# A change to a kernel

A Trainium2 kernel in raw Bass. Each change is traced through the code before it is run; then its result is given, and at the end why.

## The inputs

From the reference program:

~~~python
D_MODEL = 1024
BATCH = 1
SEQ = 1024
DEPTH = 1
CHUNK = 64
Q_BLOCK = 128
RET_HEADS = 4
RET_DK = 128
RET_DV = 256
RET_QK = RET_HEADS * RET_DK
RET_V = RET_HEADS * RET_DV
FOX_HEADS = 8
FOX_DH = 128
FOX_W = FOX_HEADS * FOX_DH
D_FF = (((8 * D_MODEL + 2) // 3 + 255) // 256) * 256
ROPE_THETA = 10000.0
EPS = 1e-6
SPLIT = (RET_QK, RET_QK, RET_V, RET_V, FOX_W, FOX_W, FOX_W, FOX_HEADS, D_MODEL, D_MODEL)
D_IN = 2 * RET_QK + 2 * RET_V + 3 * FOX_W + FOX_HEADS + 2 * D_MODEL
kernel_name = "hybrid_retention_fox_gated_block"
_drawn_inputs = setup_inputs
def setup_inputs(seed: int = 0) -> dict:
    key = jax.random.key(seed)
    ks = jax.random.split(key, 16)
    f32 = jnp.float32
    L, D = DEPTH, D_MODEL
    nrm = lambda k, shape, fan: jax.random.normal(k, shape, f32) * (fan ** -0.5)
    return {
        "x": jax.random.normal(ks[0], (BATCH, SEQ, D), f32),
        "c": jax.random.normal(ks[1], (BATCH, D), f32),
        "ada_w": nrm(ks[2], (L, D, 6 * D), D) * 0.5,
        "ada_b": 0.01 * jax.random.normal(ks[3], (L, 6 * D), f32),
        "norm1_w": 1.0 + 0.01 * jax.random.normal(ks[4], (L, D), f32),
        "w_in": nrm(ks[5], (L, D, D_IN), D),
        "b_f": 1.0 + 3.0 * jax.random.uniform(ks[6], (L, FOX_HEADS), f32),
        "ret_proj": nrm(ks[7], (L, RET_V, D), RET_V),
        "fox_proj": nrm(ks[8], (L, FOX_W, D), FOX_W),
        "w_out": nrm(ks[9], (L, D, D), D),
        "norm2_w": 1.0 + 0.01 * jax.random.normal(ks[10], (L, D), f32),
        "w_gate": nrm(ks[11], (L, D, D_FF), D),
        "w_up": nrm(ks[12], (L, D, D_FF), D),
        "w_down": nrm(ks[13], (L, D_FF, D), D_FF),
        "norm_f_w": 1.0 + 0.01 * jax.random.normal(ks[14], (D,), f32),
    }
def setup_inputs(seed=0):
    import zlib
    import numpy as np
    out = dict(_drawn_inputs(seed))
    spreads = {}
    factors = {'ada_b': 5.68, 'norm1_w': 8.0, 'norm2_w': 8.0, 'norm_f_w': 5.761}
    for name, (base, spread) in spreads.items():
        noise = np.random.default_rng([zlib.crc32(name.encode()), seed]).standard_normal(out[name].shape)
        drawn = base * np.exp(spread * noise) if base else spread * noise
        out[name] = __import__('jax').numpy.asarray(drawn.astype(out[name].dtype))
    for name, factor in factors.items():
        out[name] = (out[name] * factor).astype(out[name].dtype)
    return out
~~~

## The kernel

This version passes the check below. Parts that the changes do not touch are left out, as marked.

~~~python
import concourse.bass as bass
from concourse import mybir
from contextlib import ExitStack
import numpy as np
F32 = mybir.dt.float32
F32R = mybir.dt.float32r
ALU = mybir.AluOpType
ACT = mybir.ActivationFunctionType
P = 128
D = 1024
S = 1024
KT = D // P
TT = S // P
HALF = 512
RH, DK, DV, CHUNK = 4, 128, 256, 64
FH, DH = 8, 128
# ... lines 17 to 36 left out
    half = DK // 2
# ... lines 38 to 57 left out
def hybrid_block(nc, x, c, ada_w, ada_b, norm1_w, w_in, b_f, ret_proj, fox_proj, w_out, norm2_w,
                 w_gate, w_up, w_down, norm_f_w, k_mats, k_rope, k_ret, out):
    ds = bass.ds
    x_v = x[0].rearrange("(n p) d -> p n d", p=P)
    out_v = out[0].rearrange("(n p) d -> p n d", p=P)
    ada_v = ada_w[0]
# ... lines 64 to 75 left out
    with ctx:
        def sb(name, shape, dt=F32, stack=ctx):
            return stack.enter_context(nc.sbuf_tensor("b_" + name, shape, dt))
        def sem(name):
            return ctx.enter_context(nc.semaphore(name))
        def f(ap):
            return ap.bitcast(F32)
        ps = ctx.enter_context(nc.psum_tensor("ps", [P, 8, HALF], F32))
# ... lines 84 to 87 left out
        modT = sb("modT", [P, 48])
        nw = sb("nw", [P, 2, KT])
        amul = sb("amul", [P, KT])
        begun = sb("begun", [P, 3])
        spare = sb("spare", [P, 1])
        cvec = sb("cvec", [P, KT])
        cact = sb("cact", [P, KT])
        bf = sb("bf", [FH, 1])
        stat = sb("stat", [P, 4, TT])
        ones = sb("ones", [P, 1])
# ... lines 98 to 102 left out
        st = ExitStack()
# ... lines 104 to 113 left out
        st = carve(96)
        quad_t = sb("quad_t", [P, 4, HALF], F32, st)
        st.close()
        st = carve(32)
        f2x = sb("f2x", [P, 2, S], F32R, st)
        st.close()
        st = carve(216)
        nfrow = sb("nfrow", [P, D], F32, st)
        st.close()
        st = carve(96)
# ... lines 124 to 137 left out
        st = ExitStack()
# ... lines 139 to 142 left out
        st = carve(40)
# ... lines 144 to 146 left out
        st = carve(152)
# ... lines 148 to 150 left out
        st = carve(96)
# ... lines 152 to 154 left out
        st = carve(64)
        sq_rows = sb("sq_rows", [P, 2, D], F32, st)
        st.close()
        hT = sb("hT", [P, 2, KT, S], F32R)
        w_split = sb("w_split", [P, SLOTS, 2, 1024], F32R)
        w_stage = sb("w_stage", [P, 2, 1024])
        macc = sb("macc", [P, KT, S])
        causal_f = macc[:, 0, 0:P]
        flat = macc[:, :, :].rearrange("p k s -> p (k s)")
        ada_acc2 = flat[:, 0:4096].rearrange("p (a c) -> p a c", a=2)
# ... lines 165 to 171 stand in the diff
        ada_early = [resid0[:, 5:7, :].rearrange("p a c -> p (a c)"), ada_ring[:, 0, :], ada_ring[:, 3, :]]
        st.close()
        st = ExitStack()
# ... lines 175 to 190 left out
        st = ExitStack()
# ... lines 192 to 206 left out
        st = ExitStack()
        resid = sb("resid", [P, TT, D], F32, st)
# ... lines 209 to 214 left out
        grow = sb("grow", [P, D], F32, st)
        st.close()
        s_const = sem("s_const")
        s_identr = sem("s_identr")
        w_loaded = [sem(f"w_loaded{i}") for i in range(2)]
        w_hi = [sem(f"w_hi{i}") for i in range(SLOTS)]
# ... lines 221 to 229 stand in the diff
        s_early = [sem(f"s_early{i}") for i in range(3)]
        s_aload2 = [sem(f"s_aload2{i}") for i in range(2)]
        s_mod = sem("s_mod")
        s_modT = sem("s_modT")
        s_row = sem("s_row")
        s_rowout = sem("s_rowout")
        s_amul = sem("s_amul")
        n_sq, n_ms, n_rt, n_r, n_xn = (sem(f"n_{k}") for k in ("sq", "ms", "rt", "r", "xn"))
        n_tr, n_hi, n_lo = (sem(f"n_{k}") for k in ("tr", "hi", "lo"))
        n_tmp = [sem("n_tmp_dve"), sem("n_tmp_act")]
# ... lines 240 to 242 left out
        r_job, r_sw, r_m, r_chain, r_rot, r_hi, r_qk = (
            sem(f"r_{k}") for k in ("job", "sw", "m", "chain", "rot", "hi", "qk"))
# ... lines 245 to 252 left out
            sem(f"g_{k}") for k in ("job", "z", "abs", "exp", "ln", "scan", "store"))
        a_job, a_qkhi, a_qk, a_v, a_tr, a_vhi, a_vlo = (
            sem(f"a_{k}") for k in ("job", "qkhi", "qk", "v", "tr", "vhi", "vlo"))
# ... lines 256 to 284 left out
        def slot_turn(base, j, it=0, per=0):
            n = base + j
# ... lines 287 to 292 stand in the diff
            return 4 + 5 * p + i
        def snapped(p, i):
# ... lines 295 to 316 left out
        def later_pairs(eng, base, pairs, later):
            if pairs - 1 < 6:
                for p in range(1, pairs):
                    later(p, base + 4 + PAIR_TILES * (p - 1), 0)
                return
            assert (pairs - 1) % 2 == 0
            with eng.Fori(0, (pairs - 1) // 2) as i:
                for q in range(2):
# ... lines 325 to 342 stand in the diff
                if k == 0:
                    sp.wait_ge(s_azero, 1 + ch)
                    sp.dma_start(ada_acc2[0:1, ch - 1, :],
                                 ada_b[0:1, ch * 2048:(ch + 1) * 2048]).then_inc(s_abias, 16)
# ... lines 347 to 353 stand in the diff
                n = base + j
                slot, turn = slot_turn(base, j - 2, it, per)
                if not isinstance(turn, int) or n >= 2:
                    sp.wait_ge(w_ready[slot], turn + 1)
# ... lines 358 to 366 left out
                else:
                    load(retp[ds(h * DV + (j - 6) * P, P), :], T_RET, j, h, RET_TILES, cols=False)
# ... lines 369 to 375 stand in the diff
                retention_load(0, j)
            for n in range(2 * KT):
                later_ada(n)
                if n in (4, 6):
                    retention_load(0, 6 + (n - 4) // 2)
            with sp.Fori(0, RH - 1) as i:
                for j in range(RET_TILES):
# ... lines 383 to 511 left out
        def _(pool):
            pool.memset(ada_acc[:, :], 0.0).then_inc(s_azero, 1)
            def split(base, j, it=0, per=0, scaled=False):
# ... lines 515 to 517 left out
                hi, lo = w_split[:, slot, 0, :], w_split[:, slot, 1, :]
                pool.wait_ge(w_loaded[n % 2], 16 * (it * (per // 2) + n // 2) + 16)
                if scaled:
                    pool.tensor_tensor(src, src, grow[:, :], ALU.mult).then_inc(w_g, 1)
                return slot, turn, src, hi, lo
            def finish(base, j, part):
                slot, turn, src, hi, lo = part
# ... lines 525 to 527 left out
                pool.tensor_scalar(hi, src, 1.0, None, ALU.mult).then_inc(w_hi[slot], 1)
                pool.wait_ge(w_hi[slot], turn + 1)
                pool.tensor_tensor(lo, src, f(hi), ALU.subtract).then_inc(w_ready[slot], 1)
            def tile(base, j, it=0, per=0):
                finish(base, j, split(base, j, it, per))
            def scaled_tile(base, j, count, it=0, per=0):
                part = split(base, j, it, per, scaled=True)
                pool.wait_ge(w_g, count)
                finish(base, j, part)
            for j in range(4):
                tile(T_RET, j)
            pool.wait_ge(n_tr, 16)
            for ch in range(2):
                pool.memset(ada_acc2[:, ch, :], 0.0).then_inc(s_azero, 1)
            for j in range(4, RET_TILES):
                tile(T_RET, j)
# ... lines 544 to 549 left out
            for k in range(KT):
                pool.memset(macc[:, k, :], 0.0).then_inc(s_mzero, 1)
# ... lines 552 to 556 left out
            def pair_splits(base, pairs, sems, scaled_before):
# ... lines 558 to 587 left out
                    pool.wait_ge(sems["lo"], n + half - 1)
# ... lines 589 to 630 left out
            for c in range(len(CHUNKS)):
                n_m = CHUNKS[c][1]
                T1, T2 = dsum[:, 0, 0:n_m], dsum[:, 1, 0:n_m]
                def scale(n, buf, j):
# ... lines 635 to 669 left out
        def _(pe):
            def mm(o, l, r, start, stop):
                return pe.matmul(o, l, r, start=start, stop=stop)
# ... lines 673 to 678 left out
            def blk(t):
                return slice(t * P, (t + 1) * P)
            def job_part(bank, place, half, m0, m1):
                for m in range(m0, m1):
                    k, which = m // 3, m % 3
                    w = w_split[:, place[0], int(which == 2), blk(k)]
                    a = hT[:, int(which == 1), k, half * HALF:(half + 1) * HALF]
                    last = mm(ps[:, bank, :], w, a, m == 0, m == 23)
                return last
            def job_end(last, half, place, s):
                last.then_inc(s if half == 0 else w_used[place[0]], 1)
            def job(bank, place, half, s):
                if half == 0:
                    pe.wait_ge(w_ready[place[0]], place[1] + 1)
                job_end(job_part(bank, place, half, 0, 24), half, place, s)
            def norm_transposes(n, units):
                for u in units:
                    half, k = norm_unit(u)
                    if k == 0:
                        pe.wait_ge(n_xn, TT * n + 4 * half + 4)
                    if u >= 4:
                        pe.wait_ge(n_tmp[u % 2], 8 * n + u // 2 - 1)
# ... lines 701 to 726 stand in the diff
                for b in range(KT, 3 * KT):
                    mm(ps[:, 0, b:b + 1], ada_acc2[:, b // 16, blk(b % 16)], ones[:, :], True, True)
                for r, at in enumerate((0, D)):
                    for q in range(2):
                        last = mm(ps[0:1, 4 + 2 * r + q, :], ones[:, :],
                                  ada_acc2[:, r, at + q * HALF:at + (q + 1) * HALF], True, True)
                last.then_inc(s_mod, 1)
# ... lines 734 to 736 left out
            def ret_head(h, first):
                place = [slot_turn(T_RET, j, h, RET_TILES) for j in range(RET_TILES)]
                following = slot_turn(T_RET, RET_TILES, h, RET_TILES)
                def ret_job(j, half):
                    u = 2 * j + half
                    if u < 2:
                        pe.wait_ge(r_g, h * 4)
                    elif u < 6:
                        pe.wait_ge(r_m, h * 4 + u - 1)
                    elif u < 10:
                        pe.wait_ge(r_v, h * 4 + u - 5)
                    else:
# ... lines 749 to 763 stand in the diff
                    for b in range(4):
                        t = 4 * q + b
                        last = product(ps[:, 2 + q, blk(b)], pair(kst[:, 0], blk(t)), pair(rq2, blk(t)), True, True)
                    last.then_inc(r_sc, 1)
                ret_job(3, 0)
                ret_job(3, 1)
# ... lines 770 to 829 left out
                for u in range(4):
# ... lines 831 to 835 left out
                    for b in range(4):
                        last = pe.transpose(ps[:, 2 + e, blk(b)], ro[:, 4 * q + b, blk(e)], ident)
                    last.then_inc(r_rtr, 1)
                    if u == 1:
                        job_end(job_part(1, place[5], 1, 18, 24), 1, place[5], None)
                if first:
                    later_vectors()
# ... lines 843 to 849 stand in the diff
                for u in range(16):
# ... lines 851 to 853 left out
                    if first and u == 0:
# ... lines 855 to 882 left out
            def fox_head(base, h, more):
# ... lines 884 to 893 left out
                def next_part(m0, m1):
                    if not more:
                        for m in range(m0, m1):
                            half, at = m // 24, m % 24
# ... lines 898 to 905 left out
                    for m in range(m0, m1):
                        j, half, at = m // 48, m // 24 % 2, m % 24
# ... lines 908 to 941 left out
                def p_transposes(n):
# ... lines 943 to 947 left out
                    for t in range(max(4 * g, s), 4 * g + 4):
                        at = (t * (t + 1) // 2 + s) * P
# ... lines 950 to 956 left out
                for n, (g, s) in enumerate(steps):
# ... lines 958 to 964 left out
                    product(ps[:, 6 + g, c0:], pair(fv2[:, :, s], slice(0, DH)),
                            pair(pT2[:, n % 3], slice(c0, HALF)), s == 0, s == 4 * g + 3).then_inc(a_pv, 1)
                slot, turn = p_out
                pe.wait_ge(w_ready[slot], turn + 1)
                for u in range(16):
# ... lines 970 to 974 left out
                    last = product(ps[:, 2 + u % 4, :], pair(w_split[:, slot], blk(k)),
                                   pair(fy2, slice(q * HALF, (q + 1) * HALF)), True, True)
                    last.then_inc(a_pj if u < 15 else w_used[slot], 1)
            with pe.Fori(0, FH - 1) as h:
                fox_head(T_FOX, h, True)
# ... lines 980 to 986 stand in the diff
                        if not (isinstance(i, int) and i == 0 and e == 0):
                            pe.wait_ge(s["ga"] if which == 0 else bread, n - 1)
                        job(2 * which + half, place, half, s["job"])
                def second(i, places):
                    def part(u, e):
                        t, q = u // 2, u % 2
                        slot = places[e][0]
# ... lines 994 to 999 left out
                    pe.wait_ge(s["lo"], 4 * i + 2)
                    pe.wait_ge(w_ready[places[0][0]], places[0][1] + 1)
                    pe.wait_ge(s["acc"], 16 * i + 1)
                    for u in range(4):
                        part(u, 0)
                    pe.wait_ge(s["lo"], 4 * i + 3)
                    pe.wait_ge(w_ready[places[1][0]], places[1][1] + 1)
                    for u in range(4):
                        part(u, 1)
                    for u in range(4, 16):
                        if u == 8:
                            pe.wait_ge(s["lo"], 4 * i + 4)
                        pe.wait_ge(s["acc"], 16 * i + u - 2)
# ... lines 1013 to 1027 stand in the diff
                        for j in range(4):
                            first(j // 2, j % 2, p, place[j])
                        second(p - 1, place[4:6])
                        return
                    first(0, 0, p, place[0])
                    second(p - 1, place[1:3])
                    first(0, 1, p, place[3])
# ... lines 1035 to 1039 left out
            pair_stage(T_WO, KT // 2, pair_sems["o"], pair_sems["o"]["gb"])
# ... lines 1041 to 1049 left out
            def row_transposes(th, d):
                if th == 0:
                    bank = d
# ... lines 1053 to 1057 left out
                else:
                    bank = 4 + d % 4
# ... lines 1060 to 1082 left out
            for p in range(1, FT):
                X, Y, Z = (3 * (p % 2) + i for i in range(3))
                for u in range(Q7):
                    n = Q7 * p + u
                    bank = (X, Y, X, Z, X, Y, X)[u]
# ... lines 1088 to 1130 left out
        def _(act):
            def half_of(buf, half):
                return buf[:, half * HALF:(half + 1) * HALF]
# ... lines 1134 to 1138 left out
            def norm_rows(n, rows, xn, ready=None, scale=True, skip=()):
                for t in range(TT + 2):
                    if t < TT:
                        if ready:
                            ready(t)
                        act.activation(xn[:, t, :], rows[:, t, :], ACT.Square,
                                       accum_out=stat[:, 0, t:t + 1]).then_inc(n_sq, 1)
                    if 0 <= t - 1 < TT:
                        act.wait_ge(n_ms, n * TT + t)
                        act.activation(stat[:, 2, t - 1:t], stat[:, 1, t - 1:t], ACT.Sqrt).then_inc(n_rt, 1)
                    if t >= 2 and scale and t - 2 not in skip:
# ... lines 1150 to 1178 stand in the diff
                    unit_wait(r_job, h * 6 + j + 1, half, place[j])
                def v_copy(j):
                    for half in range(2):
                        ret_wait(j, half)
                        act.activation(half_of(vT[:, j - 2], half), ps[:, half, :], ACT.Copy).then_inc(r_v, 1)
                def gate(e, half):
                    ret_wait(4 + e, half)
                    act.activation(half_of(gT[:, e], half), ps[:, half, :], ACT.Silu).then_inc(r_g, 1)
                def state_hi(b):
# ... lines 1188 to 1190 left out
                    act.activation(state2[:, b % 3, 0, :], state, ACT.Copy).then_inc(r_stahi, 1)
                def out_copy(b):
                    act.wait_ge(r_out, h * 8 + b + 1)
                    act.activation(ro[:, b, :], ps[:, 6 + b % 2, 0:DV], ACT.Copy).then_inc(r_ro, 1)
# ... lines 1195 to 1197 left out
                act.wait_ge(r_const, 32 + h * 16)
                for u in range(4):
# ... lines 1200 to 1206 stand in the diff
                    dst = rq2[:, 0, :] if j == 0 else kst[:, 0, 0, :]
                    act.activation(half_of(dst, half), rm[:, u % 2, :], ACT.Copy).then_inc(r_hi, 1)
                v_copy(2)
                for q in range(2):
                    act.wait_ge(r_st, h * 2 + q + 1)
                    act.activation(half_of(kst[:, 1, 0], q), rm[:, q, :], ACT.Copy).then_inc(r_sthi, 1)
                v_copy(3)
                for q in range(2):
                    act.wait_ge(r_tr, h * 6 + q + 1)
                    act.activation(kd2[:, 0, 4 * q:4 * q + 4, :],
                                   ps[:, 2 + q, :].rearrange("p (b d) -> p b d", d=P), ACT.Copy,
                                   scale=rc[:, P:P + 1]).then_inc(r_trhi, 1)
# ... lines 1219 to 1243 left out
                for u in range(4):
# ... lines 1245 to 1248 left out
                    act.activation(half_of(kst[:, e, 0], q), rm[:, u % 2, :], ACT.Copy).then_inc(r_yhi, 1)
                if first:
# ... lines 1251 to 1257 stand in the diff
            act.wait_ge(r_const, 32 + 16 * RH)
            act.wait_ge(r_acc, 16 * RH)
            act.dma_start(ret_merge, macc[:, :, :].rearrange("p k s -> p (k s)")).then_inc(r_spill, 16)
            place = [slot_turn(T_FF, j) for j in range(3)]
            for half in range(2):
                unit_wait(g_job, 1, half, place[0])
                act.activation(half_of(fz[:, 0], half), ps[0:FH, half, :], ACT.Identity,
                               bias=bf[:, 0:1]).then_inc(g_z, 1)
# ... lines 1266 to 1268 left out
            act.activation(fz[:, 2, :], fz[:, 1, :], ACT.Exp, scale=-1.0).then_inc(g_exp, 1)
            act.wait_ge(g_exp, 1)
            act.activation(fz[:, 1, :], fz[:, 2, :], ACT.Ln, bias=1.0).then_inc(g_ln, 1)
            def qk_hi(n, base_count, job_count, p_of):
                j, half = n // 2, n % 2
                unit_wait(a_job, job_count + j, half, p_of[j])
                act.activation(half_of((fq2, fk2)[j][:, 0], half), ps[:, half, :], ACT.Copy,
                               scale=DH ** -0.5 if j == 0 else 1.0).then_inc(a_qkhi, 1)
# ... lines 1277 to 1282 left out
            def fox_head(base, h, more):
# ... lines 1284 to 1293 left out
                for t in range(TT):
# ... lines 1295 to 1297 left out
                    at = t * (t + 1) // 2 * P
# ... lines 1299 to 1308 left out
                for n, (g, s) in enumerate([(0, s) for s in range(4)] + [(1, s) for s in range(8)]):
# ... lines 1310 to 1313 left out
                    act.activation(pT2[:, n % 3, 0, c0:], ps[:, 4 + n % 2, c0:], ACT.Copy).then_inc(a_pthi, 1)
# ... lines 1315 to 1323 left out
            fox_head(T_FOX, FH - 1, False)
            act.wait_ge(a_acc, 16 * FH + 1)
# ... lines 1326 to 1332 stand in the diff
                    unit_wait(s["job"], 4 * i + 2 * e + 1 + which, half, place)
                    if which == 0 and n >= 2:
# ... lines 1335 to 1342 left out
            def hi_part(i, e, half, s):
                act.wait_ge(s["f"], 4 * i + 2 * e + half + 1)
                act.activation(half_of(f2_of(i, e)[:, 0], half), fin[:, half, :], ACT.Copy).then_inc(s["hi"], 1)
            def pair_act(base, pairs, s, body, before):
                first = [slot_turn(base, j) for j in range(4)]
# ... lines 1348 to 1399 left out
            def mod_block(d):
                act.wait_ge(h_tr, AFTER_QK + KT + d + 1)
                act.activation(macc[:, 4:8, d * P:(d + 1) * P], ps[:, 4 + d % 4, :].rearrange("p (b c) -> p b c", c=P),
                               ACT.Identity, scale=amul[:, d:d + 1],
                               bias=modT[:, 3 * KT + d:3 * KT + d + 1]).then_inc(h_mda, 1)
# ... lines 1405 to 1463 left out
            for p in range(1, FT):
                X, Y = 3 * (p % 2), 3 * (p % 2) + 1
# ... lines 1466 to 1526 left out
        def _(dve):
            def half_of(buf, half):
                return buf[:, half * HALF:(half + 1) * HALF]
            def tt(o, a, b, op):
                return dve.tensor_tensor(o, a, b, op)
            def lo(dst_lo, value, dst_hi):
                return tt(dst_lo, value, f(dst_hi), ALU.subtract)
            def mean(n, t):
                dve.wait_ge(n_sq, TT * n + t + 1)
                dve.tensor_scalar(stat[:, 1, t:t + 1], stat[:, 0, t:t + 1], 1.0 / D, EPS,
                                  ALU.mult, ALU.add).then_inc(n_ms, 1)
# ... lines 1538 to 1540 left out
            def norm_steps(n, t, final=None):
                if 0 <= t - 1 < TT:
                    mean(n, t - 1)
                if 0 <= t - 2 < TT:
# ... lines 1545 to 1591 stand in the diff
                    if k == 0:
                        dve.wait_ge(s_abias, 16 * ch + 32)
# ... lines 1594 to 1596 left out
                        src = ada_early[n]
# ... lines 1598 to 1604 stand in the diff
            def ret_head(h, first):
                place = [slot_turn(T_RET, j, h, RET_TILES) for j in range(RET_TILES)]
                dve.wait_ge(r_const, 32 + h * 16)
                def qk_lo(u):
# ... lines 1609 to 1611 left out
                    lo(half_of(buf[:, 1], half), rm[:, u % 2, :], half_of(buf[:, 0], half)).then_inc(r_qk, 1)
                for u in range(4):
                    half = u % 2
                    dve.wait_ge(r_sw, h * 4 + u + 1)
                    if u < 2:
# ... lines 1617 to 1623 stand in the diff
                    dve.wait_ge(r_chain, h * 4 + u + 1)
                    tt(rm[:, u % 2, :], rm[:, u % 2, :], rsw[:, :], ALU.add).then_inc(r_rot, 1)
                    if u > 0:
                        qk_lo(u - 1)
                    ada_sums(first, [u])
                qk_lo(3)
                def st_lo(q):
                    dve.wait_ge(r_sthi, h * 2 + q + 1)
                    lo(half_of(kst[:, 1, 1], q), rm[:, q, :], half_of(kst[:, 1, 0], q)).then_inc(r_stlo, 1)
                ada_sums(first, [4, 5])
                dve.wait_ge(r_qk, h * 4 + 4)
                for q in range(2):
                    dve.wait_ge(r_sc, h * 2 + q + 1)
                    tt(rm[:, q, :].rearrange("p (b t) -> p b t", t=P),
                       ps[:, 2 + q, :].rearrange("p (b t) -> p b t", t=P),
                       rc[:, 0:P].unsqueeze(1).to_broadcast([P, 4, P]), ALU.mult).then_inc(r_st, 1)
# ... lines 1640 to 1648 left out
                for n in range(4):
                    e, q = n // 2, n % 2
                    at = (slice(None), slice(4 * q, 4 * q + 4), slice(e * P, (e + 1) * P))
# ... lines 1652 to 1681 left out
                def y_lo(u):
                    q, e = u // 2, u % 2
                    dve.wait_ge(r_yhi, h * 4 + u + 1)
                    lo(half_of(kst[:, e, 1], q), rm[:, u % 2, :], half_of(kst[:, e, 0], q)).then_inc(r_ylo, 1)
                for u in range(4):
# ... lines 1687 to 1693 left out
                    tt(rm[:, u % 2, :], ps[:, 2 + e, :], half_of(gT[:, e], q), ALU.mult).then_inc(r_ym, 1)
                    if u > 0:
# ... lines 1696 to 1702 stand in the diff
                dve.wait_ge(r_acc, h * 16)
                for u in range(16):
# ... lines 1705 to 1714 left out
                    else:
                        tt(o, ps[:, 4 + u % 4, :], o, ALU.add).then_inc(r_acc, 1)
# ... lines 1717 to 1767 left out
            def fox_head(base, h, more):
                def normed(t):
                    at = t * (t + 1) // 2 * P
# ... lines 1771 to 1781 left out
                for t in range(TT):
                    n, at = (t + 1) * P, t * (t + 1) // 2 * P
# ... lines 1784 to 1860 left out
            def lo_part(i, e, half, s):
                dve.wait_ge(s["hi"], 4 * i + 2 * e + half + 1)
                buf = f2_of(i, e)
                lo(half_of(buf[:, 1], half), fin[:, half, :], half_of(buf[:, 0], half)).then_inc(s["lo"], 1)
# ... lines 1865 to 1875 left out
            def pair_dve(base, pairs, s, body, after):
                col = 1 if base == T_WO else 2
                dve.memset(begun[:, col:col + 1], 0.0).then_inc(s["acc"], 1)
                first = [slot_turn(base, j) for j in range(4)]
                body(0, 0, s, first[1])
                body(0, 1, s, first[3])
                def later(p, base, j0, it=0, per=0):
                    place = [slot_turn(base, j0 + j, it, per) for j in range(PAIR_TILES)]
                    if p == pairs - 1:
                        body(p, 0, s, place[1])
                        add_second(p - 1, s, place[5])
                        for half in range(2):
                            lo_part(p, 1, half, s)
# ... lines 1889 to 1892 left out
                later_pairs(dve, base, pairs, later)
                end = base + 4 + PAIR_TILES * (pairs - 1)
# ... lines 1895 to 1901 stand in the diff
            def mod_block(d):
                dve.wait_ge(h_tr, AFTER_QK + d + 1)
                dve.tensor_scalar(macc[:, 0:4, d * P:(d + 1) * P], ps[:, d, :].rearrange("p (b c) -> p b c", c=P),
                                  amul[:, d:d + 1], modT[:, 3 * KT + d:3 * KT + d + 1], ALU.mult, ALU.add).then_inc(h_mdd, 1)
# ... lines 1906 to 1909 left out
            def block_sums(u):
                for kp in range(2):
                    if u == 1:
                        dve.wait_ge(h_mda, AFTER_QK + 2 * kp + 2)
                        dve.wait_ge(h_lo, h_op(0, kp))
# ... lines 1915 to 1989 left out
            for p in range(1, FT):
                X, Y, Z = (3 * (p % 2) + i for i in range(3))
# ... lines 1992 to 2122 left out
~~~

## The check

Each version is built for the chip and then run in the instruction-level simulator with its race detector on. The run must end, and the outputs must be finite and agree with the reference within bounds. A version can fail by a data race, a semaphore race, a deadlock, NaN or inf, wrong values, a read of memory that it has not written, or a refusal by the build. The simulator fills memory that was never written with NaN and refuses most reads of bytes that still belong to an earlier tile. The race detector takes semaphore waits and drains, with what follows from them, as order. Queue order serves between TensorE's matmuls and transposes, except in the row-tile case below; on another engine it does not order a compute instruction's write after an earlier compute instruction's read, whatever the distance. It also counts as data races, when nothing orders them, two engines on one PSUM bank and 32-partition quadrant, reads included; two matmuls from different row tiles of one tiling mode into one bank and quadrant; and two Pool instructions in which different Q7 cores both read or both write the same 16 partitions, the cores being counted from each operand's start partition. A wait on an engine's compute instruction covers its earlier compute instructions. Most reads of SBUF or PSUM bytes last written under another tensor's name are refused, padding included.

## Change 1, to the kernel above

~~~diff
--- before.py
+++ after.py
@@ -165,7 +165,6 @@
         ada_ring2 = flat[:, 4096:8192].rearrange("p (a c) -> p a c", a=2)
         grows = flat[0:1, 4096:6144]
         st = ExitStack()
-        ntmp0 = sb("ntmp0", [P, 2, HALF], F32, st)
         ada_acc = sb("ada_acc", [P, 2048], F32, st)
         resid0 = sb("resid0", [P, TT, D], F32, st)
         ada_ring = sb("ada_ring", [P, 4, 2048], F32, st)
@@ -221,9 +220,12 @@
         w_ready = [sem(f"w_ready{i}") for i in range(SLOTS)]
         w_used = [sem(f"w_used{i}") for i in range(SLOTS)]
         w_g = sem("w_g")
-        s_x = sem("s_x")
+        s_x = [sem(f"s_x{i}") for i in range(4)]
+        s_xagain = sem("s_xagain")
+        s_cvec = sem("s_cvec")
         s_cact = sem("s_cact")
-        s_aload = [sem(f"s_aload{i}") for i in range(4)]
+        s_aload = [sem(f"s_aload{i}") for i in range(8)]
+        AUSED = 2 * KT
         s_aused = sem("s_aused")
         s_azero = sem("s_azero")
         s_abias = sem("s_abias")
@@ -287,6 +289,19 @@
             return n % SLOTS, it * (per // SLOTS) + n // SLOTS
         def may_follow(turn):
             return not isinstance(turn, int) or turn > 0
+        def ada_cols(n):
+            return slice(D, 2 * D) if n < KT else slice(0, D)
+        def ada_piece(n):
+            return ada_ring[:, n % 8 // 2, n % 2 * D:(n % 2 + 1) * D]
+        def turned(u):
+            half, k = norm_unit(u)
+            return macc[:, 4 * half:4 * half + 4, k * P:(k + 1) * P]
+        def turned_pair(i):
+            half, kp = i // 4, i % 4
+            return macc[:, 4 * half:4 * half + 4, kp * 2 * P:(kp + 1) * 2 * P].rearrange("p b (k c) -> p b k c", c=P)
+        def split_pair(hl, i):
+            half, kp = i // 4, i % 4
+            return hT[:, hl, 2 * kp:2 * kp + 2, half * HALF:(half + 1) * HALF].rearrange("p k (b c) -> p b k c", c=P)
         def norm_unit(u):
             return u // KT, u % KT
         def comb(p, i):
@@ -325,18 +340,18 @@
                     later(2 * i + 1 + q, base + 4, PAIR_TILES * q, i, 2 * PAIR_TILES)
         @block.sync
         def _(sp):
+            sp.dma_start(cvec[:, :], c).then_inc(s_cvec, 16)
             sp.dma_start(ident, k_mats[:, 0:P]).then_inc(s_const, 16)
             sp.dma_start(causal_f, k_mats[:, P:2 * P]).then_inc(s_const, 16)
-            sp.dma_start(cvec[:, :], c).then_inc(s_const, 16)
             sp.dma_start(nw[:, 0, :], norm1_w).then_inc(s_const, 16)
             sp.dma_start(nw[:, 1, :], norm2_w).then_inc(s_const, 16)
             sp.dma_start(bf[:, :], b_f).then_inc(s_const, 16)
             sp.wait_ge(s_azero, 1)
             sp.dma_start(ada_acc[0:1, :], ada_b[0:1, 0:2048]).then_inc(s_abias, 16)
-            for k in range(KT):
-                if k >= 4:
-                    sp.wait_ge(s_aused, k - 3)
-                sp.dma_start(ada_ring[:, k % 4, :], ada_v[k * P:(k + 1) * P, 0:2048]).then_inc(s_aload[k % 4], 16)
+            for n in range(AUSED):
+                if n >= 8:
+                    sp.wait_ge(s_aused, n - 7)
+                sp.dma_start(ada_piece(n), ada_v[n % KT * P:(n % KT + 1) * P, ada_cols(n)]).then_inc(s_aload[n % 8], 16)
             EARLY = len(ada_early)
             def later_ada(n):
                 ch, k = 1 + n // KT, n % KT
@@ -347,7 +362,7 @@
                 if n < EARLY:
                     return
                 if n >= EARLY + 2:
-                    sp.wait_ge(s_aused, KT + n - 1)
+                    sp.wait_ge(s_aused, AUSED + n - 1)
                 sp.dma_start(ada_ring2[:, n % 2, :],
                              ada_v[k * P:(k + 1) * P, ch * 2048:(ch + 1) * 2048]).then_inc(s_aload2[n % 2], 16)
             def load(src, base, j, it=0, per=0, cols=True):
@@ -369,7 +384,7 @@
             for j in range(2):
                 retention_load(0, j)
             sp.wait_ge(n_xn, TT)
-            sp.wait_ge(s_aused, KT)
+            sp.wait_ge(s_aused, AUSED)
             for n in range(EARLY):
                 sp.dma_start(ada_early[n], ada_v[n * P:(n + 1) * P, 2048:4096]).then_inc(s_early[n], 16)
             for j in range(2, 6):
@@ -701,26 +716,32 @@
                     for b in range(4):
                         last = pe.transpose(ps[:, 4 + u % 4, blk(b)], macc[:, 4 * half + b, blk(k)], ident)
                     last.then_inc(n_tr, 1)
-            def first_job(n, place, s, between=None):
-                pe.wait_ge(w_ready[place[0]], place[1] + 1)
-                for k in range(KT):
-                    norm_transposes(n, [KT + k])
-                    pe.wait_ge(n_lo, 16 * n + k + 1)
-                    last = job_part(0, place, 0, 3 * k, 3 * k + 3)
-                job_end(last, 0, place, s)
-                if between:
-                    between()
-                pe.wait_ge(n_lo, 16 * n + 16)
-                job(1, place, 1, s)
-            pe.wait_ge(s_const, 96)
+            def first_jobs(places):
+                for place in places:
+                    pe.wait_ge(w_ready[place[0]], place[1] + 1)
+                for half in range(2):
+                    for k in range(KT):
+                        if half == 0:
+                            norm_transposes(0, [KT + k])
+                        if k % 2 == 0:
+                            pe.wait_ge(n_lo, 4 * half + k // 2 + 1)
+                        last = [job_part(2 * j + half, places[j], half, 3 * k, 3 * k + 3) for j in range(2)]
+                    for j in range(2):
+                        job_end(last[j], half, places[j], r_job)
+            pe.wait_ge(s_const, 80)
             pe.wait_ge(s_identr, 3)
-            pe.wait_ge(s_aused, KT)
-            for b in range(16):
-                last = mm(ps[:, 0, b:b + 1], ada_acc[:, blk(b)], ones[:, :], True, True)
-            last.then_inc(s_mod, 1)
-            norm_transposes(0, range(KT))
+            def vectors(n):
+                pe.wait_ge(s_aused, (n + 1) * KT)
+                for b in range(KT):
+                    at = ada_cols(n * KT).start + b * P
+                    last = mm(ps[:, n, b:b + 1], ada_acc[:, at:at + P], ones[:, :], True, True)
+                last.then_inc(s_mod, 1)
+            vectors(0)
+            norm_transposes(0, range(4))
+            vectors(1)
+            norm_transposes(0, range(4, KT))
             def later_vectors():
-                pe.wait_ge(s_aused, 3 * KT)
+                pe.wait_ge(s_aused, AUSED + 2 * KT)
                 pe.wait_ge(r_state, 7)
                 pe.wait_ge(r_ro, 8)
                 pe.wait_ge(r_g, 4)
@@ -749,15 +770,15 @@
                         pe.wait_ge(r_g, h * 4 + u - 9)
                     job(u % 2, place[j], half, r_job)
                 if first:
-                    pe.wait_ge(s_modT, 1)
-                    first_job(0, place[0], r_job, lambda: job(2, place[1], 0, r_job))
+                    pe.wait_ge(s_modT, 2)
+                    first_jobs(place[0:2])
                 else:
                     rest_begun(place[0], r_job)
                     ret_job(0, 1)
                 for j in (1, 2):
                     if not (first and j == 1):
                         ret_job(j, 0)
-                    ret_job(j, 1)
+                        ret_job(j, 1)
                 pe.wait_ge(r_qk, h * 4 + 4)
                 pe.wait_ge(r_ym, h * 4)
                 for q in range(2):
@@ -843,7 +864,7 @@
                 pe.wait_ge(w_ready[following[0]], following[1] + 1)
                 pe.wait_ge(r_g, h * 4 + 3)
                 if first:
-                    pe.wait_ge(s_modT, 2)
+                    pe.wait_ge(s_modT, 3)
                 job_part(0, following, 0, 0, BEGUN)
                 for slot, turn in place[6:]:
                     pe.wait_ge(w_ready[slot], turn + 1)
@@ -980,7 +1001,7 @@
             fox_head(T_FOX, FH - 1, False)
             pe.wait_ge(a_acc, 16 * FH + 1)
             pe.wait_ge(a_v, 2 * FH)
-            def pair_stage(base, pairs, s, bread, norm=None):
+            def pair_stage(base, pairs, s, bread):
                 def first(e, which, i, place):
                     for half in range(2):
                         n = 4 * i + 2 * e + half
@@ -1013,15 +1034,7 @@
                         part(u, 0)
                         part(u, 1)
                 for j in range(4):
-                    if norm is not None and j < 2:
-                        if j == 0:
-                            norm_transposes(norm, range(KT))
-                            first_job(norm, slot_turn(base, 0), s["job"],
-                                      lambda: job(2, slot_turn(base, 1), 0, s["job"]))
-                        else:
-                            job(3, slot_turn(base, 1), 1, s["job"])
-                    elif norm is not None or j > 0:
-                        first(j // 2, j % 2, 0, slot_turn(base, j))
+                    first(j // 2, j % 2, 0, slot_turn(base, j))
                 def later(p, base, j0, it=0, per=0):
                     place = [slot_turn(base, j0 + j, it, per) for j in range(PAIR_TILES)]
                     if p == pairs - 1:
@@ -1150,29 +1163,29 @@
                         act.wait_ge(n_r, n * TT + t - 1)
                         act.activation(xn[:, t - 2, :], rows[:, t - 2, :], ACT.Copy,
                                        scale=stat[:, 3, t - 2:t - 1]).then_inc(n_xn, 1)
-            def norm_hi(n, shift_col, tmp):
-                depth = tmp.shape[1]
-                act.wait_ge(s_amul, n + 1)
-                for u in range(16):
-                    half, k = norm_unit(u)
-                    if u % 2 == 1:
-                        act.wait_ge(n_tr, 16 * n + u + 1)
-                        if u >= depth:
-                            act.wait_ge(n_lo, 16 * n + u - depth + 1)
-                        act.activation(tmp[:, u % depth, :], ps[:, 4 + u % 4, :], ACT.Identity,
-                                       scale=amul[:, k:k + 1],
-                                       bias=modT[:, shift_col + k:shift_col + k + 1]).then_inc(n_tmp[1], 1)
-                    act.wait_ge(n_tmp[u % 2], 8 * n + u // 2 + 1)
-                    act.activation(half_of(hT[:, 0, k], half), tmp[:, u % depth, :], ACT.Copy).then_inc(n_hi, 1)
-            act.dma_start(resid0[:, :, :], x_v).then_inc(s_x, 16)
+            def norm_hi():
+                act.wait_ge(s_amul, 1)
+                act.wait_ge(s_modT, 2)
+                for u in range(1, 16, 2):
+                    k = norm_unit(u)[1]
+                    act.wait_ge(n_tr, u + 1)
+                    act.activation(turned(u), ps[:, 4 + u % 4, :].rearrange("p (b c) -> p b c", c=P), ACT.Identity,
+                                   scale=amul[:, k:k + 1], bias=modT[:, k:k + 1]).then_inc(n_tmp[1], 1)
+                    act.wait_ge(n_tmp[0], u // 2 + 1)
+                    act.wait_ge(n_tmp[1], u // 2 + 1)
+                    act.activation(split_pair(0, u // 2), turned_pair(u // 2), ACT.Copy).then_inc(n_hi, 1)
+            for i in range(4):
+                act.dma_start(resid0[:, 2 * i:2 * i + 2, :], x_v[:, 2 * i:2 * i + 2, :]).then_inc(s_x[i], 16)
+            act.wait_ge(s_cvec, 16)
+            act.activation(cact[:, :], cvec[:, :], ACT.Silu).then_inc(s_cact, 1)
+            act.wait_ge(s_identr, 2)
+            def x_rows(t):
+                if t % 2 == 0:
+                    act.wait_ge(s_x[t // 2], 16)
+            norm_rows(0, resid0, macc, x_rows)
             act.dma_start(rope[:, :, :], k_rope.rearrange("p (a s) -> p a s", a=2)).then_inc(r_const, 16)
             act.dma_start(rc[:, :], k_ret[0]).then_inc(r_const, 16)
-            act.wait_ge(s_const, 96)
-            act.activation(cact[:, :], cvec[:, :], ACT.Silu).then_inc(s_cact, 1)
-            act.wait_ge(s_x, 16)
-            act.wait_ge(s_identr, 2)
-            norm_rows(0, resid0, macc)
-            norm_hi(0, 0, ntmp0)
+            norm_hi()
             def ret_head(h, first):
                 place = [slot_turn(T_RET, j, h, RET_TILES) for j in range(RET_TILES)]
                 def ret_wait(j, half):
@@ -1200,7 +1213,7 @@
                     j, half = u // 2, u % 2
                     ret_wait(j, half)
                     act.wait_ge(r_rot, h * 4 + u)
-                    bank = 2 if first and u == 2 else half
+                    bank = 2 + half if first and u >= 2 else half
                     act.activation(rsw[0:P // 2, :], ps[P // 2:P, bank, :], ACT.Copy)
                     act.activation(rsw[P // 2:P, :], ps[0:P // 2, bank, :], ACT.Copy).then_inc(r_sw, 1)
                     act.wait_ge(r_rot, h * 4 + u + 1)
@@ -1251,7 +1264,7 @@
                     act.wait_ge(s_row, 4)
                     act.dma_start(g_rows.rearrange("(o a) b -> o (a b)", o=1), grows).then_inc(s_rowout, 16)
                 act.dma_start(rc[:, :], k_ret[ds(h + 1, 1)].rearrange("o p c -> p (o c)")).then_inc(r_const, 16)
-            act.wait_ge(n_lo, 16)
+            act.wait_ge(n_lo, 8)
             ret_head(0, True)
             with act.Fori(0, RH - 1) as i:
                 ret_head(i + 1, False)
@@ -1326,7 +1339,7 @@
             act.dma_start(grow[:, :], g_rows[0:1, :].partition_broadcast(P)).then_inc(pair_sems["o"]["grow"], 16)
             for e in range(2):
                 act.dma_start(mret[:, e, :], ret_merge[:, e * S:(e + 1) * S]).then_inc(o_mret[e], 16)
-            act.dma_start(resid[:, :, :], x_v).then_inc(s_x, 16)
+            act.dma_start(resid[:, :, :], x_v).then_inc(s_xagain, 16)
             def sigmoids(i, e, which, place, s):
                 for half in range(2):
                     n = 4 * i + 2 * e + half
@@ -1545,47 +1558,45 @@
                     inverse(n, t - 2)
                 if final and 0 <= t - 3 < TT:
                     final(t - 3)
-            def modulate(n, shift_col, tmp):
-                depth = tmp.shape[1]
-                def lo_part(u):
-                    half, k = norm_unit(u)
-                    dve.wait_ge(n_hi, 16 * n + u + 1)
-                    lo(half_of(hT[:, 1, k], half), tmp[:, u % depth, :], half_of(hT[:, 0, k], half)).then_inc(n_lo, 1)
-                for u in range(16):
-                    half, k = norm_unit(u)
-                    if u % 2 == 0:
-                        dve.wait_ge(n_tr, 16 * n + u + 1)
-                        if u >= depth:
-                            dve.wait_ge(n_lo, 16 * n + u - depth + 1)
-                        dve.tensor_scalar(tmp[:, u % depth, :], ps[:, 4 + u % 4, :], amul[:, k:k + 1],
-                                          modT[:, shift_col + k:shift_col + k + 1],
-                                          ALU.mult, ALU.add).then_inc(n_tmp[0], 1)
-                    if u >= depth // 2:
-                        lo_part(u - depth // 2)
-                for u in range(16 - depth // 2, 16):
-                    lo_part(u)
-            dve.wait_ge(s_const, 96)
+            def modulate():
+                def lo_pair(i):
+                    dve.wait_ge(n_hi, i + 1)
+                    lo(split_pair(1, i), turned_pair(i), split_pair(0, i)).then_inc(n_lo, 1)
+                dve.wait_ge(s_amul, 1)
+                dve.wait_ge(s_modT, 2)
+                for u in range(0, 16, 2):
+                    k = norm_unit(u)[1]
+                    dve.wait_ge(n_tr, u + 1)
+                    dve.tensor_scalar(turned(u), ps[:, 4 + u % 4, :].rearrange("p (b c) -> p b c", c=P), amul[:, k:k + 1],
+                                      modT[:, k:k + 1], ALU.mult, ALU.add).then_inc(n_tmp[0], 1)
+                    if u >= 2:
+                        lo_pair(u // 2 - 1)
+                lo_pair(7)
+            dve.wait_ge(s_const, 80)
             dve.tensor_copy(identR[:, :], ident).then_inc(s_identr, 1)
             dve.tensor_copy(causalR[:, :], causal_f).then_inc(s_identr, 1)
             dve.memset(ones[:, :], 1.0).then_inc(s_identr, 1)
             dve.wait_ge(s_cact, 1)
             dve.wait_ge(s_abias, 16)
-            for k in range(KT):
-                dve.wait_ge(s_aload[k % 4], 16 * (k // 4) + 16)
-                if k > 0:
-                    dve.wait_ge(s_aused, k)
-                dve.scalar_tensor_tensor(out=ada_acc[:, :], in0=ada_ring[:, k % 4, :], scalar=cact[:, k:k + 1],
-                                         in1=ada_acc[:, :], op0=ALU.mult, op1=ALU.add).then_inc(s_aused, 1)
-                norm_steps(0, k + 1)
-            for t in range(TT + 1, TT + 2):
-                norm_steps(0, t)
-            dve.wait_ge(s_mod, 1)
-            dve.tensor_copy(modT[:, 0:16], ps[:, 0, 0:16]).then_inc(s_modT, 1)
-            dve.wait_ge(s_modT, 1)
-            dve.scalar_tensor_tensor(out=amul[:, :], in0=modT[:, KT:2 * KT], scalar=1.0, in1=nw[:, 0, :],
-                                     op0=ALU.add, op1=ALU.mult).then_inc(s_amul, 1)
-            dve.wait_ge(s_amul, 1)
-            modulate(0, 0, ntmp0)
+            for n in range(AUSED):
+                dve.wait_ge(s_aload[n % 8], 16 * (n // 8) + 16)
+                if n > 0:
+                    dve.wait_ge(s_aused, n)
+                acc = ada_acc[:, ada_cols(n)]
+                dve.scalar_tensor_tensor(out=acc, in0=ada_piece(n), scalar=cact[:, n % KT:n % KT + 1],
+                                         in1=acc, op0=ALU.mult, op1=ALU.add).then_inc(s_aused, 1)
+                if n % 2 == 1:
+                    norm_steps(0, n // 2 + 1)
+                if n == 12:
+                    dve.wait_ge(s_mod, 1)
+                    dve.tensor_copy(modT[:, KT:2 * KT], ps[:, 0, 0:KT]).then_inc(s_modT, 1)
+                    dve.wait_ge(s_modT, 1)
+                    dve.scalar_tensor_tensor(out=amul[:, :], in0=modT[:, KT:2 * KT], scalar=1.0, in1=nw[:, 0, :],
+                                             op0=ALU.add, op1=ALU.mult).then_inc(s_amul, 1)
+            norm_steps(0, TT + 1)
+            dve.wait_ge(s_mod, 2)
+            dve.tensor_copy(modT[:, 0:KT], ps[:, 1, 0:KT]).then_inc(s_modT, 1)
+            modulate()
             def ada_sums(first, units):
                 for n in units if first else ():
                     ch, k = n // KT, n % KT
@@ -1598,7 +1609,7 @@
                     else:
                         dve.wait_ge(s_aload2[n % 2], 16 * ((n - early) // 2) + 16)
                         src = ada_ring2[:, n % 2, :]
-                    dve.wait_ge(s_aused, KT + n)
+                    dve.wait_ge(s_aused, AUSED + n)
                     dve.scalar_tensor_tensor(out=ada_acc2[:, ch, :], in0=src,
                                              scalar=cact[:, k:k + 1], in1=ada_acc2[:, ch, :],
                                              op0=ALU.mult, op1=ALU.add).then_inc(s_aused, 1)
@@ -1617,7 +1628,7 @@
                         dve.wait_ge(r_ylo, h * 4)
                     else:
                         dve.wait_ge(r_qk, h * 4 + u - 1)
-                    bank = 2 if first and u == 2 else half
+                    bank = 2 + half if first and u >= 2 else half
                     tt(rm[:, u % 2, :], ps[:, bank, :], half_of(rope[:, 0], half), ALU.mult).then_inc(r_m, 1)
                     tt(rsw[:, :], rsw[:, :], half_of(rope[:, 1], half), ALU.mult).then_inc(r_chain, 1)
                     dve.wait_ge(r_m, h * 4 + u + 1)
@@ -1696,7 +1707,7 @@
                         y_lo(u - 1)
                 y_lo(3)
                 if first:
-                    dve.wait_ge(s_mod, 2)
+                    dve.wait_ge(s_mod, 3)
                     dve.tensor_copy(modT[:, 3 * KT:5 * KT], ps[:, 0, KT:3 * KT]).then_inc(s_modT, 1)
                     for n in range(4):
                         dve.tensor_copy(grows[:, n * HALF:(n + 1) * HALF], ps[0:1, 4 + n, :]).then_inc(s_row, 1)
@@ -1895,7 +1906,7 @@
                 add_second(pairs - 1, s, slot_turn(end, 1), after)
             dve.scalar_tensor_tensor(out=amul[:, :], in0=modT[:, 4 * KT:5 * KT], scalar=1.0, in1=nw[:, 1, :],
                                      op0=ALU.add, op1=ALU.mult).then_inc(s_amul, 1)
-            dve.wait_ge(s_x, 32)
+            dve.wait_ge(s_xagain, 16)
             pair_dve(T_WO, KT // 2, pair_sems["o"], lambda i, e, s, place: merge(i, e, s),
                      lambda t: norm_steps(1, t))
             dve.wait_ge(s_amul, 2)
~~~

### Trace

1. The hunks in order.
   - `ntmp0` is dropped, so `ada_acc`, `resid0` and `ada_ring` move down.
   - `s_x` becomes four semaphores. `s_xagain`, `s_cvec`, eight `s_aload` and `AUSED = 16` are new.
   - New helpers `ada_cols`, `ada_piece`, `turned`, `turned_pair` and `split_pair` address `ada_ring`, `macc` and `hT`.
   - SP: `cvec` goes first. Sixteen half-width ada loads replace eight. The later thresholds use `AUSED`.
   - PE: `first_job` becomes `first_jobs` (banks 0 to 3), and `vectors(0)` and `vectors(1)` use banks 0 and 1. `s_modT`/`s_mod` thresholds rise by one, and the unused `norm` path goes.
   - ACT: `norm_hi` writes `turned(u)` in `macc`. Loads of x are split in four, `s_cact` comes earlier, and banks are 2+half for u>=2.
   - DVE: `modulate` works in pairs through `macc`, and the ada sums run in 16 pieces.

2. Semaphore counts. `s_const` now takes five DMAs (ident, causal, two nw, bf), 80, matching `wait_ge(s_const, 80)`. `cvec` has its own semaphore, which ACT awaits before Silu, and DVE reaches `cact` through `s_cact`. `s_x[i]` gets 16 each. The reload of x uses `s_xagain` with 16. These agree.

3. Ada ring. Piece n sits at slot n%8 // 2, column half n%2, so 8 pieces fill 4 x 2048. Load n=8 waits `s_aused` 1, and n=15 waits 8. DVE for n=15 waits `s_aload[7]` at 32, and load 15 was issued only after `s_aused` 8, which covers DVE's wait for load 7. `ada_cols`: n<8 fills 1024:2048 (scale), the rest 0:1024 (shift). `vectors(0)` waits 8 and reads columns 1024 up while DVE writes 0:1024; these are disjoint.

4. Deadlock at start? DVE at n=12 waits `s_mod` 1. PE gives it after `s_aused` 8, which is met. PE then needs `n_xn` 4. `norm_steps(0, t)` runs at odd n with t=n//2+1, so t=5 at n=9 supplies `inverse` of row 3. Units 0 to 3 go to banks 4 to 7. `vectors(1)` waits 16, and DVE then waits `s_mod` 2 before `modulate`. Units 4 to 7 need `n_tmp` at 1, 1, 2, 2, which follow from units 0 to 3. No cycle.

5. `first_jobs` by hand. Half 0, k=0: transpose unit 8 (after `n_tmp[0]` 3), wait `n_lo` 1. `lo_pair(0)` runs on DVE at u=2, needing `n_hi` 1, already reachable. k=6: unit 14, wait `n_lo` 4. `lo_pair(3)` runs at u=8 and needs unit 8 only. k=7: unit 15 after `n_tmp[1]` 6. Half 1 waits `n_lo` 5 to 8, with `lo_pair(7)` last. This runs through.

6. PSUM. Jobs write banks 0, 2, then 1, 3. PE waits `s_modT` 2, so the `modT` copies out of banks 0 and 1 are finished. Accumulations use one bank each; interleaving two groups in different banks leaves each group's bits alone, since the Trainium skill's PSUM page limits the clearing by a first matmul to its own bank. ACT and DVE read 2+half for u=2, 3, matching the writers. The scores into banks 2 and 3 wait `r_qk` 4, which covers those reads.

7. In-place use of `macc`, against the transposes. `turned(u)` overwrites the blocks `macc[:, 4*half+b, blk(k)]` that unit u's four transposes read, and both writers wait `n_tr` u+1 first. Closed by that wait. `causal_f` in `macc` row 0 is copied before `s_identr` 2, which ACT awaits before `norm_rows`.

8. `macc` is alive for longer now. Who takes it next? `ada_acc2` is flat 0:4096, rows 0 to 3. Pool runs `pool.wait_ge(n_tr, 16)` and then the memset. Is half 0 finished by then? PE waited `n_lo` 4 at k=6, before unit 15's transposes gave `n_tr` 16. Pairs 0 to 3 are written, copied and subtracted, so rows 0 to 3 are free.

9. `ada_ring2` is flat 4096:8192, rows 4 to 7, that is, half 1 of `turned`. SP writes it in `later_ada`. Trips: n=0 has k=0, so `sp.wait_ge(s_azero, 1 + ch)` with ch=1 waits 2. n=1 and n=2 return, as `EARLY` is 3. n=3 is below `EARLY + 2` = 5, so no `s_aused` wait, and SP issues the DMA into `ada_ring2[:, 1, :]`, flat 6144:8192, rows 6 and 7. n=4 writes rows 4 and 5 likewise.

10. Does `s_azero` 2 cover half 1? It means Pool's first `ada_acc2` memset, hence `n_tr` 16. PE's waits before unit 15 reach `n_tmp[0]` 6 (units to 10), `n_tmp[1]` 6 (units to 11) and `n_lo` 4. The writes of `turned(12)` to `turned(15)` cannot be covered: `turned(15)` itself starts only after `n_tr` 16. The `split_pair` copies and `lo_pair` for pairs 6 and 7 come later still. All touch `macc[:, 4:8, ...]`.

11. Could another SP wait close it? Before n=3, SP waits `n_xn` 8, `s_aused` 16 and the `w_ready` of tiles 0 to 3 in loads 2 to 5. `n_xn` and `s_aused` 16 precede `modulate`. Pool splits tiles 0 to 3 before its `n_tr` wait. If a slot were reused among them, tile 3 would need `w_used`. The value of `SLOTS` is left out, but `per // SLOTS` must be exact for 8 retention tiles, and `place[6:]` plus `following` need three live tiles, so it is at least 4 and tiles 0 to 3 are first turns. The unprinted rest of `load` issues the stage DMA; no printed line carries `n_lo` 8 to SP. Formerly the half-1 values went to `ntmp0`, and `n_tr` 16 was enough to free `macc`. Nothing orders this DMA now.

12. Remaining: `hT` pair views. `split_pair` gives [P, 4, 2, 128] on both sides, consistent with `turned_pair`. ACT and DVE write F32R halves, and PE waits `n_lo`, each of which follows `n_hi`. `later_vectors` waits `AUSED + 16` and `s_modT` 3 follows the third `s_mod`. These agree.

13. Forecast: the build and early waits should go through. The first fault is SP's DMA for n=3 (and n=4) into `macc` rows 4 to 7, unordered with the ACT/DVE writes of `turned(12..15)` and with the reads of the last pairs. A missing order of this kind exists on every schedule, so a data race report should come before any wrong value is compared.

Verdict before the run: it fails with a data race (chance of passing: 7 in 100).

### Result

The version failed with a data race.

~~~text
RaceCondition: Single-core race (core 0)
WRITE(b_macc) without proper synchronization with prior op READ(b_macc) which is DVE instruction #49, but this WRITE is only synchronized with DVE instructions through #48. The current op is SDMA packets on HWDGE queue of SP (qSPDynamicHW) engines 0,1,2,3,4,5,6,7,8,9,10,11,12,13,14,15 (#33 on engine 0).
Prior Instruction I-10653 : DVE TensorTensor wait:S[n_hi]>=5 out=[dt.float32r@b_hT_set+8704:[[16384, 128], [128, 4], [1024, 2], [1, 128]]] in=[dt.float32@b_macc_set+4096:[[8192, 128], [1024, 4], [1, 256]], dt.float32@b_hT_set+512:[[16384, 128], [128, 4], [1024, 2], [1, 128]]] op=AluOpType.subtract  update:S[n_lo]++1
Current Instruction I-101 :  SP DMACopy out=[dt.float32@b_macc_set+6144:[[8192, 128], [1, 2048]]] in=[dt.float32@in_ada_w_set+2361344:[[6144, 128], [1, 2048]]] queue=qSPDynamicHW mode=Copy oob_is_err=True cce_op=AluOpType.bypass single_packet=False ant_dge_precooked=True  update:S[s_aload21]+=16
~~~

## Trying a fix

Steps 9 to 11 found this. The SP write at `b_macc` offset 6144 is `later_ada(3)`, hence `s_aload21`. DVE #49, with `n_hi` at 5, is `lo_pair(4)` reading half 1. SP's order reaches only #48; it needs `n_lo` 8.

~~~diff
--- before.py
+++ after.py
@@ -362,4 +362,6 @@
                 if n < EARLY:
                     return
+                if n == EARLY:
+                    sp.wait_ge(n_lo, 8)
                 if n >= EARLY + 2:
                     sp.wait_ge(s_aused, AUSED + n - 1)
~~~

`n_lo` 8 follows every `lo_pair`, which follows the ACT copies and all `turned` writes, so both first DMAs into `ada_ring2` are ordered. Tiles 0 and 1 are already loaded and `modulate` needs nothing later from SP, so no cycle appears. The remaining risk is a hidden fault: without `ntmp0`, the `ada_early` views lie 4096 bytes lower per partition, and the retention buffers that may share those bytes are left out. Chance of passing: 77 in 100.

The patched version stopped with an error in the simulator.

~~~text
RuntimeError: Attempt to read from psum tensor ps but that data is in the middle of an accumulation group. 
~~~

### A second try, on top of the first

The first cause held: the race on `b_macc` is gone, and a fault it hid now shows. The message names `ps` but no bank or instruction. In `pair_stage`, the old guard `elif norm is not None or j > 0` skipped j = 0 when `norm` was None, as in the printed `T_WO` call. The change deleted that guard with the `norm` path, so `first(0, 0, 0, ...)` now runs. The last `fox_head` likely performs this job already: under `not more`, `next_part` splits m into halves of 24, as `job_part` does. Tile 0 would then restart the groups in banks 0 and 1 and count `s["job"]` twice, while `sigmoids` reads on the first count. The repair must start at j = 1; delaying readers would leave the surplus count.

~~~diff
--- before.py
+++ after.py
@@ -1036,5 +1036,5 @@
                         part(u, 0)
                         part(u, 1)
-                for j in range(4):
+                for j in range(1, 4):
                     first(j // 2, j % 2, 0, slot_turn(base, j))
                 def later(p, base, j0, it=0, per=0):
~~~

Starting at j = 1 restores exactly the jobs issued by the passing kernel, so each tile is multiplied once and `s["job"]` keeps its four counts per pair. No wait is added, so no new cycle arises. Two risks remain: the message named no bank, so another read might be at fault, and later stages have not been seen to finish. The retention counts and banks, recounted, agree, which favours a pass. Chance of passing: 86 in 100.

The patched version passed the check.

The pass bears out both cures: `n_lo` 8 orders the first loads into `ada_ring2`, and `range(1, 4)` drops a surplus job. It was not run on a chip, and the second hunk was not tested alone. That `next_part` performs j = 0 rests partly on left-out lines. What is given up is the overlap of those loads with the end of `modulate`.

## Why change 1 failed

A DMA write needs a chain of waits or explicit drains that covers the compute engines' earlier reads and writes of its bytes. The race message reports a breach of this rule. Formerly half 1's reads after the transposes went to `ntmp0`, so `n_tr` 16 freed those rows of `macc`.

The second rule: a guard deleted with a dead parameter must be replaced by what it did at the value still in use. With `norm` None it kept j = 0 out of `pair_stage`, so that job was not issued there.

A chip could be harmed by the race too: the Trainium skill's architecture page has engines synchronise only through semaphores, so the DMA can put `ada_w` data under values still being read. Whether the timing would hit is not run.

The trace in hindsight. The forecast was right about the first fault. Steps 9 and 10 decided it: no `s_aused` wait at n=3, and a chain ending at `n_tr` 16. The result settles step 11's doubt about the unprinted part of `load`; its bound on `SLOTS` was an inference from printed lines, since the value of `SLOTS` is left out.

Step 10 starts the uncovered reads at "pairs 6 and 7"; `lo_pair(4)`, `lo_pair(5)` and ACT's copy of pair 5 are uncovered as well, and `lo_pair(4)` was reported.

Step 1 says "the unused `norm` path goes". The hunk also drops the `j > 0` guard, and no step examined this. With the race cured, the run of the first try stopped on a read inside an accumulation group, and the patched version, which starts at j = 1, passed. Step 6 looked for such reads only around `first_jobs`; this one came from the surplus job in `pair_stage`.

To carry over. When scratch values move into a buffer that a DMA or another engine writes later, check that the later write's wait covers the last access to the new values, row range by row range, since a semaphore that freed the old contents may come too early. When a dead path is removed, evaluate its conditions at the values still passed and keep skipping what they skipped.
